# A change to a kernel

A Trainium2 kernel in raw Bass. Each change is traced through the code before it is run; then its result is given, and at the end why.

## The inputs

From the reference program:

~~~python
D_MODEL = 1024
BATCH = 1
SEQ = 1024
DEPTH = 1
D_MIX = D_MODEL
RWKV_HEAD = 64
RWKV_HEADS = 8
RWKV_WIDTH = RWKV_HEADS * RWKV_HEAD
DECAY_LORA = 64
ICLR_LORA = 64
GATE_LORA = 128
MLA_HEADS = 8
MLA_NOPE = 64
MLA_ROPE = 32
MLA_V = 64
MLA_WIDTH = MLA_HEADS * MLA_V
Q_LORA = 384
KV_LORA = 256
ROPE_BASE = 10000.0
ATTN_BLOCK = 128
D_FF = 4 * D_MODEL
ALPHA = (2 * DEPTH) ** 0.25
BETA = (8 * DEPTH) ** -0.25
LN_EPS = 1e-5
RMS_EPS = 1e-6
GN_EPS = 64e-5
RWKV_SPLITS = [RWKV_WIDTH, RWKV_WIDTH, RWKV_WIDTH, DECAY_LORA, ICLR_LORA, GATE_LORA]
MLA_SPLITS = [Q_LORA, KV_LORA, MLA_ROPE]
RWKV_COLS = sum(RWKV_SPLITS)
MLA_COLS = sum(MLA_SPLITS)
IN_COLS = RWKV_COLS + MLA_COLS
kernel_name = "hymba_rwkv7_mla_deepnorm_layer"
_drawn_inputs = setup_inputs
def setup_inputs(seed: int = 0) -> dict:
    key = jax.random.key(seed)
    ks = jax.random.split(key, 26)
    f32 = jnp.float32
    nrm = lambda k, shape, s: jax.random.normal(k, shape, f32) * s
    L = DEPTH
    x = jax.random.normal(ks[0], (BATCH, SEQ, D_MODEL), f32)
    offset = jax.random.randint(ks[1], (BATCH, 1), 0, 4096, dtype=jnp.int32)
    positions = (offset + jnp.arange(SEQ, dtype=jnp.int32)[None, :]).astype(jnp.int32)
    return {
        "x": x,
        "positions": positions,
        "w_in": nrm(ks[2], (L, D_MODEL, IN_COLS), D_MODEL ** -0.5),
        "shift_mu": jax.random.uniform(ks[3], (L, RWKV_COLS), f32),
        "decay_w0": jax.random.uniform(ks[4], (L, RWKV_WIDTH), f32, -5.0, 1.0),
        "decay_w2": nrm(ks[5], (L, DECAY_LORA, RWKV_WIDTH), 0.1),
        "iclr_a0": nrm(ks[6], (L, RWKV_WIDTH), 0.5),
        "iclr_a2": nrm(ks[7], (L, ICLR_LORA, RWKV_WIDTH), 0.1),
        "gate_g2": nrm(ks[8], (L, GATE_LORA, RWKV_WIDTH), GATE_LORA ** -0.5),
        "k_k": 0.85 + nrm(ks[9], (L, RWKV_WIDTH), 0.05),
        "k_a": 1.0 + nrm(ks[10], (L, RWKV_WIDTH), 0.05),
        "r_k": nrm(ks[11], (L, RWKV_HEADS, RWKV_HEAD), 0.1),
        "lnx_g": 1.0 + nrm(ks[12], (L, RWKV_WIDTH), 0.1),
        "lnx_b": nrm(ks[13], (L, RWKV_WIDTH), 0.01),
        "q_norm_g": 1.0 + nrm(ks[14], (L, Q_LORA), 0.1),
        "w_uq": nrm(ks[15], (L, Q_LORA, MLA_HEADS * (MLA_NOPE + MLA_ROPE)), Q_LORA ** -0.5),
        "kv_norm_g": 1.0 + nrm(ks[16], (L, KV_LORA), 0.1),
        "w_ukv": nrm(ks[17], (L, KV_LORA, MLA_HEADS * (MLA_NOPE + MLA_V)), KV_LORA ** -0.5),
        "w_out": nrm(ks[18], (L, D_MIX, D_MODEL), BETA * D_MIX ** -0.5),
        "ln1_g": 1.0 + nrm(ks[19], (L, D_MODEL), 0.1),
        "ln1_b": nrm(ks[20], (L, D_MODEL), 0.01),
        "w_ffn1": nrm(ks[21], (L, D_MODEL, D_FF), D_MODEL ** -0.5),
        "w_ffn2": nrm(ks[22], (L, D_FF, D_MODEL), BETA * D_FF ** -0.5),
        "ln2_g": 1.0 + nrm(ks[23], (L, D_MODEL), 0.1),
        "ln2_b": nrm(ks[24], (L, D_MODEL), 0.01),
    }
def setup_inputs(seed=0):
    import zlib
    import numpy as np
    out = dict(_drawn_inputs(seed))
    spreads = {}
    factors = {'decay_w2': 5.632,
     'k_k': 61.592,
     'k_a': 17.667,
     'lnx_g': 8.275,
     'lnx_b': 64.0,
     'q_norm_g': 8.0,
     'kv_norm_g': 7.917,
     'ln1_b': 5.671,
     'ln2_b': 5.711}
    for name, (base, spread) in spreads.items():
        noise = np.random.default_rng([zlib.crc32(name.encode()), seed]).standard_normal(out[name].shape)
        drawn = base * np.exp(spread * noise) if base else spread * noise
        out[name] = __import__('jax').numpy.asarray(drawn.astype(out[name].dtype))
    for name, factor in factors.items():
        out[name] = (out[name] * factor).astype(out[name].dtype)
    return out
~~~

## The kernel

This version passes the check below. Parts that the changes do not touch are left out, as marked.

~~~python
from contextlib import ExitStack
import numpy as np
import concourse.bass as bass
from concourse import mybir
ALU = mybir.AluOpType
ACT = mybir.ActivationFunctionType
F32 = mybir.dt.float32
F32R = mybir.dt.float32r
I32 = mybir.dt.int32
AX_X = mybir.AxisListType.X
P = 128
D = 1024
S = 1024
KT = D // P
TT = S // P
HALF = 512
# ... lines 17 to 60 left out
    def wait(self, n=None):
# ... lines 62 to 73 left out
def sems(nc, ctx, *names):
    return [ctx.enter_context(nc.semaphore(n)) for n in names]
def project3(nc, outs, w_hi, w_lo, r_hi, r_lo, tiles):
    for kt in range(tiles):
        for n, (w, r) in enumerate(((w_hi, r_hi), (w_hi, r_lo), (w_lo, r_hi))):
# ... lines 79 to 96 left out
        last = nc.tensor.matmul(out[:, c, tt, :], square[:, tt * P:(tt + 1) * P], ones_block[:, 0:P:HD],
                                start=True, stop=True)
# ... lines 99 to 113 left out
def input_projection(nc, mem, k, t, x, w_in, positions):
    x_tok = mem.at("x_tok", 38 + 48, [P, TT, D])
    x_hi = mem.at("xT_hi", 118, [P, KT, S], F32R)
    x_lo = mem.at("xT_lo", 150, [P, KT, S], F32R)
    w_raw = [mem.at(f"win_raw{j}", 182 + 4 * j, [P, KT, P]) for j in range(2)]
    w_hi = [mem.at(f"win_hi{j}", 190 + 4 * j, [P, KT, P], F32R) for j in range(2)]
    w_lo = [mem.at(f"win_lo{j}", 198 + 4 * j, [P, KT, P], F32R) for j in range(2)]
    hT, cols, ident, ps = k.hT, k.cols, k.ident, k.ps
# ... lines 122 to 175 left out
    with ExitStack() as ctx:
        consts_in, cols_in, xT_ready, xhi_done, xlo_done, keep_done = sems(
# ... lines 178 to 180 left out
        w_split = sems(nc, ctx, "a_w_split0", "a_w_split1")
        w_whi = sems(nc, ctx, "a_w_hi0", "a_w_hi1")
        slab_mm = sems(nc, ctx, "a_slab_mm0", "a_slab_mm1")
# ... lines 184 to 203 left out
        def _(sp):
# ... lines 205 to 213 left out
            sp.dma_start(pos[:], positions.to_broadcast([P, S])).then_inc(pos_in, 16)
            def load(j, n):
                if n < TRIPS:
                    sp.wait_ge(w_split[j], n)
                    sp.dma_start(w_raw[j][:], w_in[2 * PAIR[n] + j]).then_inc(w_in_sem[j], 16)
            def slab_leaves(j, n):
                if n >= FIRST_ROT:
                    sp.wait_ge(h_mixed[j], n + 1)
                    slab = 2 * PAIR[n] + j
                    dst = k.r_d[:, slab - T_R, :] if slab < T_K else k.v_d[:, slab - T_V, :]
                    sp.dma_start(dst, rotating[j][:]).then_inc(slab_out[j], 16)
            def later_weights():
                sp.wait_ge(a_mm, RT)
                sp.wait_ge(decayed, 2 * RT)
                sp.wait_ge(cum_out, 16 * RT)
                sp.wait_ge(low_mm, RT - 1)
                sp.wait_ge(beta_out[0], 16 * RT // 2)
                for src, at, raw in ((t["w_uq"], slice(HD, HD + ROPE), k.w_rot[0]),
                                     (t["w_ukv"], slice(0, HD), k.w_key[0])):
                    heads = src[:, :, :, at].rearrange("h p c n -> p c h n")
                    for c in range(heads.shape[1]):
                        sp.dma_start(raw[:, c, :, :], heads[:, c, :, :]).then_inc(up_in, 16)
            load(0, 1)
            for n in range(TRIPS):
                c = n - FIRST_C
                if n:
                    slab_leaves(1, n - 1)
                load(1, n + 1)
                if n == 0:
                    sp.dma_start(w_lora[:], t["w_lora"]).then_inc(lora_in, 16)
                    sp.dma_start(chunk_mask[:], t["chunk_mask"]).then_inc(lora_in, 16)
                if 0 < c <= RT:
                    sp.wait_ge(keys_decayed, c)
                    sp.dma_start(k.kk_d[:, c - 1, :], all_of(kk)).then_inc(kk_out, 16)
                    sp.wait_ge(beta_ready, c)
                    sp.dma_start(k.beta_d[:, c - 1, :], all_of(beta[(c - 1) % 2])).then_inc(beta_out[(c - 1) % 2], 16)
                if 0 <= c < RT:
                    sp.wait_ge(cum_done, c + 1)
                    sp.dma_start(k.cum_d[:, c, :], all_of(cum)).then_inc(cum_out, 16)
                slab_leaves(0, n)
                load(0, n + 2)
                if n == FIRST_C:
                    sp.wait_ge(rotated, 1)
                    for j in range(4):
                        for i, part in enumerate((pe32, sw32)):
                            sp.dma_start(k.trig_d[i, 32 * j:32 * j + 32, :], trig[part, :]).then_inc(trig_out, 16)
                if n == TRIPS - 1:
                    later_weights()
                if 0 <= c < RT:
                    sp.wait_ge(blend_done, c + 1)
                    sp.dma_start(k.key_d[:, c, :], hT[:, T_K + c, :]).then_inc(key_out, 16)
                if 0 < c <= RT:
                    sp.wait_ge(low_ready, c)
                    for p in range(2):
                        sp.dma_start(matrices(k.low_d)[c - 1, :, p].rearrange("m r j -> r m j"), low[own[p], :, :])\
                            .then_inc(low_out, 16)
            sp.wait_ge(low_mm, RT)
            sp.wait_ge(beta_out[1], 16 * RT // 2)
            heads = t["w_ukv"][:, :, :, HD:P].rearrange("h p c n -> p c h n")
            for c in range(KVLT):
                sp.dma_start(k.w_val[0][:, c, :, :], heads[:, c, :, :]).then_inc(val_in, 16)
            slab_leaves(1, TRIPS - 1)
            for j in range(2):
                sp.wait_ge(slab_out[j], 16 * (TRIPS - FIRST_ROT))
                sp.wait_ge(beta_out[j], 16 * RT // 2)
            sp.wait_ge(kk_out, 16 * RT)
            sp.wait_ge(key_out, 16 * RT)
            sp.wait_ge(low_out, 32 * RT)
            sp.wait_ge(trig_out, 16 * 8)
        @block.tensor
        def _(pe):
            mm = nc.tensor.matmul
            pe.wait_ge(consts_in, 16)
            for g in range(2):
                for tt in range(4):
                    pe.wait_ge(x_in[4 * g + tt], 16)
                    for kt in range(KT):
                        if g and tt == 0:
                            pe.wait_ge(xlo_done, kt + 1)
                        last = nc.tensor.transpose(ps[:, kt, tt * P:(tt + 1) * P],
# ... lines 294 to 301 stand in the diff
                    if kt == at:
                        between()
                    for i, (w, r) in enumerate(((w_hi, x_hi), (w_hi, x_lo), (w_lo, x_hi))):
                        for b in range(2):
                            last = mm(ps[:, 2 * j + b, :], w[j][:, kt, :], r[:, kt, b * HALF:(b + 1) * HALF],
                                      start=kt == 0 and i == 0, stop=kt == KT - 1 and i == 2)
                last.then_inc(slab_mm[j], 1)
            def latent_sums():
                pe.wait_ge(init, 1)
                for n in range(2):
                    pe.wait_ge(summed, n + 1)
                    for b in range(2):
                        last = mm(ps[:, 4 + 2 * n + b, :], ones[:], square[:, n, b * HALF:(b + 1) * HALF],
                                  start=True, stop=True)
                    last.then_inc(sum_mm, 1)
            def key_sums(cs, j, n):
                def go():
                    pe.wait_ge(h_mixed[j], n)
                    pe.wait_ge(ones_in, 16)
                    for c in cs:
                        pe.wait_ge(keys_squared, c + 1)
                        head_stats(nc, sums(c), key_square[c], k.ones_block, c).then_inc(keys_summed, 1)
                return go
            def lora(c):
                if c == 0:
                    pe.wait_ge(lora_in, 32)
                    pe.wait_ge(tanh_done, 1)
                    pe.wait_ge(rooted, 2)
                if c >= 1:
                    pe.wait_ge(logw_done, c)
                    pe.wait_ge(rate_done, c)
                    pe.wait_ge(kk_done, c)
                if c >= 2:
                    pe.wait_ge(low_ready, c - 1)
                for i, (bank, done) in enumerate(((Z, z_mm), (A_, a_mm))):
                    for b in range(2):
                        last = mm(ps[:, bank + b, :], w_lora[:, i, c * P:(c + 1) * P],
                                  hT[:, T_WA, b * HALF:(b + 1) * HALF], start=True, stop=True)
                    last.then_inc(done, 1)
            def spread_norm(c):
                pe.wait_ge(rate_done, c + 1)
                pe.wait_ge(wide_done, c + 1)
                spread_stats(nc, [ps[:, W, :], ps[:, W + 1, :]], wide, ident).then_inc(spread, 1)
            def low_products(c):
                pe.wait_ge(logw_done, min(c + 2, RT))
                pe.wait_ge(keys_decayed, c + 1)
                pe.wait_ge(beta_ready, c + 1)
                for m in range(NC_):
                    for rows in own:
                        last = mm(flat(X)[rows, m * CH:(m + 1) * CH], beta[c % 2][rows, m, :], kk[rows, m, :],
                                  start=True, stop=True)
                last.then_inc(low_mm, 1)
            for n in range(TRIPS):
                c = n - FIRST_C
                if 0 <= c < RT:
# ... lines 357 to 363 stand in the diff
                if n == 3:
                    latent_sums()
                if 0 < c <= RT:
                    low_products(c - 1)
                if 0 <= c < RT:
                    spread_norm(c)
                if n == 6:
                    pe.wait_ge(keys_rooted, RT)
                if n in (4, 5):
                    slab(n, 1, 4, key_sums((n - 4,), 0, n + 1))
                else:
                    slab(n, 1)
            pe.wait_ge(latents_lo, QLT + KVLT)
            for done, (w, at, tiles) in enumerate(((k.w_rot, Z, range(QLT)), (k.w_key, A_, range(QLT, QLT + KVLT)))):
                pe.wait_ge(up_lo, done + 1)
                if at == Z:
                    pe.wait_ge(low_ready, RT)
                else:
                    pe.wait_ge(kk_done, RT)
                up_product(nc, (ps[:, at, :], ps[:, at + 1, :]), w, 0, k.lat_hi, k.lat_lo, tiles)
        @block.scalar
        def _(act):
            A = nc.scalar.activation
            for n in range(2 * KT):
                g, kt = divmod(n, KT)
                act.wait_ge(xT_ready, n + 1)
                A(x_hi[:, kt, g * HALF:(g + 1) * HALF], ps[:, kt, :], ACT.Copy).then_inc(xhi_done, 1)
            act.wait_ge(keep_done, 1)
            def evict(n, j):
                act.wait_ge(slab_mm[j], n + 1)
                if n > FIRST_ROT:
                    act.wait_ge(slab_out[j], 16 * (n - FIRST_ROT))
                slab = 2 * PAIR[n] + j
                A(place(n, j), flat(2 * j), ACT.Identity, scale=keep[:, slab:slab + 1]).then_inc(h_scaled[j], 1)
            def key_squares(c):
                act.wait_ge(h_mixed[c % 2], 5 + c // 2)
                if c == 1:
                    act.wait_ge(keys_summed, 1)
                if c == 2:
                    act.wait_ge(latents_lo, QLT + KVLT)
                A(key_square[c][:], hT[:, T_K + c, :], ACT.Square, scale=cols[:, C_KK + c:C_KK + c + 1])\
                    .then_inc(keys_squared, 1)
            def key_root(c):
                act.wait_ge(keys_summed, c + 1 if c < 2 else RT)
                A(norm[:, c, :, :], sums(c)[:, c, :, :], ACT.Sqrt).then_inc(keys_rooted, 1)
            def round_latents(cs):
                for c in cs:
                    act.wait_ge(normed, c + 1)
                    A(k.lat_hi[c][:], hT[:, T_CQ + c, :], ACT.Copy).then_inc(latents_hi, 1)
            def rates(c):
                act.wait_ge(z_mm, c + 1)
                if c == 0:
                    act.wait_ge(normed, QLT)
                    act.wait_ge(rotated, 1)
                if c == 1:
                    act.wait_ge(spread, 1)
                    act.wait_ge(keys_summed, 2)
                if c >= 2:
                    act.wait_ge(low_out, 32 * (c - 1))
                    act.wait_ge(beta_out[c % 2], 16 * (c // 2))
                A(all_of(logw), flat(Z), ACT.Sigmoid, bias=cols[:, C_W0 + c:C_W0 + c + 1]).then_inc(logw_done, 1)
                act.wait_ge(a_mm, c + 1)
                A(all_of(beta[c % 2]), flat(A_), ACT.Sigmoid, bias=cols[:, C_A0 + c:C_A0 + c + 1]).then_inc(rate_done, 1)
                act.wait_ge(rate_done, c + 1)
                if c:
                    act.wait_ge(beta_ready, c)
                A(rate[:], all_of(beta[c % 2]), ACT.Identity, scale=cols[:, C_KA + c:C_KA + c + 1],
                  bias=keep_a[:, c:c + 1]).then_inc(key_rate, 1)
            def decays(c):
                act.wait_ge(cum_done, c + 1)
                if c:
                    act.wait_ge(keys_decayed, c)
                A(decay[:], cum[:], ACT.Exp, scale=-EXP_M05).then_inc(decayed, 1)
            def undecays(c):
                act.wait_ge(blend_done, c + 1)
                A(undecay[:], cum[:], ACT.Exp, scale=EXP_M05).then_inc(decayed, 1)
            evict(0, 0)
            evict(0, 1)
            evict(1, 0)
            evict(1, 1)
# ... lines 444 to 500 left out
        def _(dve):
# ... lines 502 to 505 left out
            def split(j, n):
                if n < TRIPS:
                    dve.wait_ge(w_in_sem[j], 16 * (n + 1))
                    split2(nc, dve, w_raw[j][:], w_hi[j][:], w_lo[j][:], w_whi[j], n + 1, w_split[j])
# ... lines 510 to 624 left out
            for g in range(2):
                cut = slice(g * HALF, (g + 1) * HALF)
                for kt in range(KT):
                    dve.wait_ge(xhi_done, g * KT + kt + 1)
                    V.tensor_tensor(x_lo[:, kt, cut], ps[:, kt, :], x_hi[:, kt, cut].bitcast(F32), ALU.subtract)\
                        .then_inc(xlo_done, 1)
# ... lines 631 to 676 left out
def mla(nc, mem, k, t):
    input_projection(nc, mem, k, t, *k.layer_in)
    hT, ident, ones, ps = k.hT, k.ident, k.ones, k.ps
# ... lines 680 to 775 left out
    with ExitStack() as ctx:
# ... lines 777 to 886 left out
        def _(pe):
            mm = nc.tensor.matmul
            def left(name):
# ... lines 890 to 892 left out
                elif kind == "rot":
# ... lines 894 to 908 left out
            def values(i, banks):
                for b in range(2):
                    at = slice((2 * i + b) * P, (2 * i + b + 1) * P)
                    for c in range(KVLT):
                        for n, (r, w) in enumerate(((lat_hi, w_val[1]), (lat_lo, w_val[1]), (lat_hi, w_val[2]))):
                            last = mm(ps[:, banks[b], :], r[QLT + c][:, at],
# ... lines 915 to 936 left out
            def s_item(h, qt):
                z = h % SETS
                if qt == S_ORDER[0]:
# ... lines 940 to 942 left out
                    elif h:
                        rows_out(h)
                q = q_hi[z][0:96, qt * P:(qt + 1) * P]
                for n, b in enumerate(BANKS[qt]):
# ... lines 947 to 950 left out
                    last = mm(ps[:, b, 0:width], q, k_hi[z][0:96, keys], start=True, stop=not diag)
                    if diag:
                        last = mm(ps[:, b, width - P:width], causal_r[:], ident_r[:], start=False, stop=True)
                    last.then_inc(item[b], 1)
            def m_item(h):
                for b in range(2):
# ... lines 957 to 959 left out
                    for n in range(4):
                        last = mm(ps[0:1, b, n * P:(n + 1) * P], top_r[:, 4 * b + n:4 * b + n + 1], ident_r[:],
                                  start=True, stop=True)
                    last.then_inc(item[b], 1)
            def st(h, kt):
# ... lines 965 to 970 left out
                for b in range(2):
# ... lines 972 to 978 left out
                    for n, (kk, qq) in enumerate(((k_hi, q_hi), (k_hi, q_lo), (k_lo, q_hi))):
                        last = mm(out, kk[z][0:97, keys], qq[z][0:97, q], start=n == 0, stop=n == 2 and not diag)
                    if diag:
                        last = mm(out[:, 0:P], ident_r[:], causal_r[:], start=False, stop=True)
                last.then_inc(st_ready, 1)
            def pv(h, kt):
# ... lines 985 to 988 left out
                for b in range(2):
# ... lines 990 to 992 left out
                    last = mm(ps[:, O[b], lo - b * HALF:HALF], pair[:, 64 * (h % 2):64 * (h % 2) + P],
                              probs[kt % 3][:, lo:(b + 1) * HALF], start=kt == 0, stop=kt == (3, 7)[b])
                last.then_inc(pv_done, 1)
            def sweep(h, more):
                turns = LATE_TURNS if h + 1 in LATE else TURNS
                def turn(what):
# ... lines 999 to 1002 left out
                    elif what == "m":
# ... lines 1004 to 1262 left out
        last = nc.tensor.matmul(outs[tt // 4][:, at:at + P], wide[:, tt * P:(tt + 1) * P], ident[:], start=True, stop=True)
# ... lines 1264 to 1270 left out
def rwkv_chunks(nc, mem, k):
    ident, ps = k.ident, k.ps
# ... lines 1273 to 1310 left out
    with ExitStack() as ctx:
# ... lines 1312 to 1345 left out
        def _(pe):
            mm = nc.tensor.matmul
            def rhs_step(n):
# ... lines 1349 to 1354 left out
                for c in range(RT):
                    for p in range(2):
                        mm(ps[own[p], B_RY, cols(c)], ks[q][own[p], c, A_, :], v_tok[q][own[p], c, :],
                           start=True, stop=False)
                    for p in range(2):
                        last = mm(ps[own[p], B_RY, cols(c)], kk_all[own[p], c, now(n)], state[q][own[p], c, :],
                                  start=False, stop=True)
                last.then_inc(rhs_mm, 1)
            def sa_step(n):
                pe.wait_ge(rhs_ready, n + 1)
                pe.wait_ge(xt_up, n + 1)
                for c in range(RT):
                    for p in range(2):
                        last = mm(ps[own[p], B_SA, cols(c)], inv_t[n % 3][own[p], c, :], rhs[own[p], c, :],
                                  start=True, stop=True)
                last.then_inc(sa_mm, 1)
            def state_step(n):
# ... lines 1372 to 1374 left out
                for c in range(RT):
                    for p in range(2):
                        mm(ps[own[p], B_SA, cols(c)], bk_tok[q][own[p], K, c, :], v_tok[q][own[p], c, :],
                           start=True, stop=False)
                    for p in range(2):
                        last = mm(ps[own[p], B_SA, cols(c)], bk_tok[q][own[p], B, c, :], u[own[p], c, :],
                                  start=False, stop=True)
                last.then_inc(s_mm, 1)
            def y_step(n):
                q, a = n % 2, n % 3
                for c in range(RT):
                    for p in range(2):
                        mm(ps[own[p], B_RY, cols(Y0 + c)], state[q][own[p], c, :], rd[a][own[p], c, :],
                           start=True, stop=False)
                    for p in range(2):
                        mm(ps[own[p], B_RY, cols(Y0 + c)], v_tok[q][own[p], c, :], ks[q][own[p], c, R, :],
                           start=False, stop=False)
                    for p in range(2):
                        last = mm(ps[own[p], B_RY, cols(Y0 + c)], u[own[p], c, :], bs[q][own[p], c, :],
                                  start=False, stop=True)
                last.then_inc(y_mm, 1)
            def scores_step(m):
# ... lines 1397 to 1401 left out
                for c in range(RT):
                    for p in range(2):
                        mm(ps[own[p], B_KS, cols(2 * c + A_)], kd[q][own[p], c, :], kk_all[own[p], c, now(m)],
                           start=True, stop=True)
                    for p in range(2):
                        mm(ps[own[p], B_KS, cols(2 * c + R)], kd[q][own[p], c, :], rd[a][own[p], c, :],
                           start=True, stop=True)
                    for p in range(2):
                        last = mm(ps[own[p], B_B, cols(c)], beta[own[p], c, now(m)], rd[a][own[p], c, :],
                                  start=True, stop=True)
                last.then_inc(scores_mm, 1)
            def transposes(m):
# ... lines 1414 to 1419 left out
                for c in range(RT):
                    for p in range(2):
                        mm(ps[own[p], B_BKT, cols(B * RT + c)], beta[own[p], c, now(m)], k.eye[own[p], :],
                           start=True, stop=True)
                    for p in range(2):
                        mm(ps[own[p], B_BKT, cols(K * RT + c)], kd[q][own[p], c, :], k.eye[own[p], :],
# ... lines 1426 to 1430 left out
                for c in range(RT):
                    for p in range(2):
                        last = mm(ps[own[p], B_V, cols(c)], hT[own[p], T_V + c, now(m)], centre[own[p], :],
                                  start=True, stop=True)
                last.then_inc(tr_done, 1)
            def product(bank, lhsT, rhs_of, at=0):
                for c in range(RT):
                    for p in range(2):
                        last = mm(ps[own[p], bank, cols(at + c)], lhsT[own[p], c, :], rhs_of[own[p], c, :],
# ... lines 1440 to 1512 left out
        def _(dve):
# ... lines 1514 to 1553 left out
            def last_head_split(n):
# ... lines 1555 to 1558 left out
                elif n == 1:
# ... lines 1560 to 1607 left out
def mix_ffn(nc, mem, k, t, out):
    ps, x1, ident = k.ps, k.x1, k.ident
# ... lines 1610 to 1617 left out
    w_hi = mem.at("wout_hi", 126, [P, KT, D], F32R)
    w_lo = mem.at("wout_lo", 158, [P, KT, D], F32R)
# ... lines 1620 to 1628 left out
    x_hi, x_lo = k.x1T_hi, k.x1T_lo
# ... lines 1630 to 1642 left out
    MOVING = {
        "p1": (lambda kt: x_hi[:, kt, LO], lambda kt: x_lo[:, kt, LO]),
        "p2": (lambda kt: x_hi[:, HK + kt, LO], lambda kt: x_lo[:, HK + kt, LO]),
        "p3": (lambda kt: x_hi[:, HK + kt, HI], lambda kt: x_lo[:, HK + kt, HI]),
        "p4": (lambda kt: t_hi[4][:, kt, :], lambda kt: t_lo[4][:, kt, :]),
        "p5": (lambda kt: x_hi[:, kt, HI], lambda kt: x_lo[:, kt, HI]),
# ... lines 1649 to 1696 left out
    READ = {"p1": 1, "p6": 1, "p7": 2, "p5": 4, "p3": 5, "p2": 6, "p4": 7}
# ... lines 1698 to 1739 left out
    banks = lambda b, n: ps[:, b:b + n, :]
    with ExitStack() as ctx:
        x_in, rows_in, init, w_whi, w_split, mix_mm, mixed, var_done, sd_done, scaled, normed, last_normed = sems(
# ... lines 1743 to 1771 left out
        def _(sp):
# ... lines 1773 to 1775 left out
            for i in range(AHEAD, KT):
                sp.wait_ge(w_split, i - AHEAD + 1)
# ... lines 1778 to 1809 left out
            sp.wait_ge(w_split, KT)
# ... lines 1811 to 1884 left out
        def _(pe):
            def products(tt, kts):
                tok, bank = slice(tt * P, (tt + 1) * P), mix_bank(tt)
                for kt in kts:
                    y_hi, y_lo = y(kt)
                    for n, (a, w) in enumerate(((y_hi, w_hi), (y_hi, w_lo), (y_lo, w_hi))):
# ... lines 1891 to 1926 left out
            def early(i):
                pe.wait_ge(w_split, i + 1)
# ... lines 1929 to 1945 left out
            def plain(u, i, cut, kts):
                if cut == LO:
                    right = lambda kt: (x_hi[:, kt, LO], x_lo[:, kt, LO])
                else:
                    right = lambda kt: (t_hi[4][:, kt, :], t_lo[4][:, kt, :]) if kt < HK else (x_hi[:, kt, HI], x_lo[:, kt, HI])
# ... lines 1951 to 1989 left out
            for c in range(RT):
# ... lines 1991 to 1996 left out
                pe.wait_ge(w_split, 5 + c)
# ... lines 1998 to 2054 left out
            for u in range(PLAIN, NU):
                for name in ORDER:
# ... lines 2057 to 2059 left out
                    elif 4 <= n < 8:
                        pe.wait_ge(relu0, n + 1)
                    elif n >= 8:
# ... lines 2063 to 2096 left out
        def _(act):
# ... lines 2098 to 2105 left out
            def squares(h, c):
# ... lines 2107 to 2109 left out
                elif h:
                    act.wait_ge(spread, RT - 1 + c)
                A(square[c % 2][:], y_all[:, c, half[h]], ACT.Square).then_inc(sq_done, 1)
            def out_high(i):
                if i >= AHEAD:
                    act.wait_ge(w_in[i % AHEAD], 16 * (i // AHEAD))
                A(w_hi[:, W_ORDER[i], :], w_raw[i % AHEAD][:], COPY).then_inc(w_whi, 1)
# ... lines 2117 to 2165 left out
            for kt in range(KT):
                act.wait_ge(xlo_ready, kt + 1)
                A(xt_raw[:, kt, :], ps[:, kt % 4, :], COPY).then_inc(xraw_done, 1)
                A(x_hi[:, kt, LO], ps[:, kt % 4, :], COPY).then_inc(xlow_hi, 1)
# ... lines 2170 to 2173 left out
            def second_half(kt):
# ... lines 2175 to 2178 left out
                A(x_hi[:, HK + kt, HI], ps[:, b22_bank(kt), :], COPY).then_inc(b22_hi, 1)
            def high_t(n, kt):
                made = {1: t1_made, 2: t2_made, 3: t3_made, 4: t4_made}[n]
                src = {1: b12_raw[:, kt, :], 2: xt_raw[:, kt, :], 3: t3_raw[:, kt, :], 4: xt_raw[:, HK + kt, :]}[n]
                dst = x_hi[:, kt, HI] if n == 1 else t_hi[n][:, kt, :]
# ... lines 2184 to 2266 left out
        def _(dve):
# ... lines 2268 to 2278 left out
            def out_low(i):
                dve.wait_ge(w_whi, i + 1)
                V.tensor_tensor(w_lo[:, W_ORDER[i], :], w_raw[i % AHEAD][:], w_hi[:, W_ORDER[i], :].bitcast(F32), ALU.subtract)\
                    .then_inc(w_split, 1)
# ... lines 2283 to 2356 left out
            for tt in range(2, TT):
                if tt == TT - 1:
                    for kt in range(KT):
                        dve.wait_ge(xraw_done, kt + 1)
                        dve.wait_ge(xlow_hi, kt + 1)
                        V.tensor_tensor(x_lo[:, kt, LO], xt_raw[:, kt, :], x_hi[:, kt, LO].bitcast(F32), ALU.subtract)\
# ... lines 2363 to 2380 left out
            def second_half(kt):
# ... lines 2382 to 2385 left out
                V.tensor_tensor(x_lo[:, HK + kt, HI], ps[:, b22_bank(kt), :], x_hi[:, HK + kt, HI].bitcast(F32), ALU.subtract)\
                    .then_inc(b22_lo, 1)
                V.tensor_tensor(t3_raw[:, kt, :], ps[:, b22_bank(kt), :], b12_raw[:, kt, :], ALU.subtract).then_inc(t3_made, 1)
            def low_t(n, kt):
                src = {1: b12_raw[:, kt, :], 2: xt_raw[:, kt, :], 3: t3_raw[:, kt, :], 4: xt_raw[:, HK + kt, :]}[n]
                hi, lo = (x_hi[:, kt, HI], x_lo[:, kt, HI]) if n == 1 else (t_hi[n][:, kt, :], t_lo[n][:, kt, :])
# ... lines 2392 to 2471 left out
            def read(i):
# ... lines 2473 to 2479 left out
                elif i == 3:
# ... lines 2481 to 2484 left out
                elif i == 4:
# ... lines 2486 to 2543 left out
        def _(pool):
            G = nc.gpsimd
            step = k.pool_steps.on(pool)
            def sums(u):
# ... lines 2548 to 2551 left out
                elif u == 3:
# ... lines 2553 to 2671 left out
        k.ps = ctx.enter_context(nc.psum_tensor("banks", [P, 8, HALF], F32))
# ... lines 2673 to 2680 left out
def lay_out(i):
# ... lines 2682 to 2685 left out
    last = np.concatenate([np.zeros((D, HD), np.float32), pe, pe[:, swap]], axis=1)
# ... lines 2687 to 2705 left out
    merge = np.stack([m for mm in merge for m in (mm, mm.T)], axis=1).astype(np.int32)
# ... lines 2707 to 2730 left out
~~~

## The check

Each version is built for the chip and then run in the instruction-level simulator with its race detector on. The run must end, and the outputs must be finite and agree with the reference within bounds. A version can fail by a data race, a semaphore race, a deadlock, NaN or inf, wrong values, a read of memory that it has not written, or a refusal by the build. The simulator fills memory that was never written with NaN and refuses most reads of bytes that still belong to an earlier tile.

## Change 1, to the kernel above

~~~diff
--- before.py
+++ after.py
@@ -294,8 +294,15 @@
                                                    x_tok[:, 4 * g + tt, kt * P:(kt + 1) * P], ident[:])
                         if tt == 3:
                             last.then_inc(xT_ready, 1)
-            pe.wait_ge(xlo_done, 2 * KT)
-            pe.wait_ge(xhi_done, 2 * KT)
+            def first_slab():
+                pe.wait_ge(w_split[0], 1)
+                for b in range(2):
+                    for kt in range(KT):
+                        pe.wait_ge(xlo_done, KT * b + kt + 1 if b else max(kt + 1, KT + 1))
+                        for i, (w, r) in enumerate(((w_hi, x_hi), (w_hi, x_lo), (w_lo, x_hi))):
+                            last = mm(ps[:, b, :], w[0][:, kt, :], r[:, kt, b * HALF:(b + 1) * HALF],
+                                      start=kt == 0 and i == 0, stop=kt == KT - 1 and i == 2)
+                last.then_inc(slab_mm[0], 1)
             def slab(n, j, at=None, between=None):
                 pe.wait_ge(w_split[j], n + 1)
                 for kt in range(KT):
@@ -357,7 +364,9 @@
                     lora(c)
                 if n in (5, 6):
                     pe.wait_ge(keys_rooted, n - 4)
-                if n == 6:
+                if n == 0:
+                    first_slab()
+                elif n == 6:
                     slab(n, 0, 5, key_sums((2, 3), 1, 6))
                 else:
                     slab(n, 0)
~~~

### Trace

**Step 1. The diff, hunk by hunk.**
- Hunk 1 removes `pe.wait_ge(xlo_done, 2 * KT)` and `pe.wait_ge(xhi_done, 2 * KT)`, which stood between the transposes and the first slab.
- Hunk 1 also adds `first_slab()`. It waits on `w_split[0]` and on staged values of `xlo_done`, reads `w_hi[0]`, `w_lo[0]`, `x_hi` and `x_lo`, writes PSUM banks 0 and 1, and increments `slab_mm[0]` once.
- Hunk 2 calls `first_slab()` at n = 0 in place of `slab(0, 0)`. The `n == 6` branch becomes an `elif`, and the other trips are unchanged.

**Step 2. Arithmetic of the new loop.** KT = 8. The old slab took kt outside and b inside. The new one takes b outside, so bank 0 gets 24 matmuls and then bank 1 gets 24. In each bank `start` is true only at kt = 0, i = 0, and `stop` only at kt = 7, i = 2. Each bank holds one group of 512 fp32 columns over 128 partitions, so the accumulation is the same sum. Operands, shapes and dtypes match those in `slab`. The order of kt and i within a bank is the same too, so the values do not change if the inputs are ready.

**Step 3. The count of `slab_mm[0]`.** The old call incremented it once at n = 0, and so does `last.then_inc(slab_mm[0], 1)`. That `last` is the final matmul of bank 1. The Trainium skill's TensorE page says matmuls complete in program order, so bank 0 is also finished by then. `evict(0, 0)` waits for `slab_mm[0]` at 1 and reads `flat(0)`, banks 0 and 1. Trip 1 wants 2 and gets it from `slab(1, 0)`. The count agrees.

**Step 4. Who produces `xlo_done`?** The vector engine runs, for g = 0, 1 and kt = 0..7:
`dve.wait_ge(xhi_done, g * KT + kt + 1)`
`V.tensor_tensor(x_lo[:, kt, cut], ps[:, kt, :], x_hi[:, kt, cut].bitcast(F32), ALU.subtract)`.
Each one increments `xlo_done`. Value 8 g + kt + 1 therefore means that bank kt of round g has been read by the vector engine. The scalar engine's `A(x_hi[...], ps[:, kt, :], ACT.Copy)` on the same bank is covered as well, because the subtract waits for `xhi_done`. The removed `xhi_done` wait is thus carried by `xlo_done` wherever the matching `xlo_done` value is awaited.

**Step 5. Are the operands ready for b = 0?** The wait is `max(kt + 1, KT + 1)`: kt = 0 gives max(1, 9) = 9, kt = 4 gives max(5, 9) = 9, kt = 7 gives max(8, 9) = 9. It is always 9. The matmuls read columns 0 to 511 of `x_hi` and `x_lo`, the g = 0 half, complete at 8. Every read is ordered.

**Step 6. Are the operands ready for b = 1?** The wait is 8 + kt + 1: 9 at kt = 0, 13 at kt = 4, 16 at kt = 7. The matmul at kt reads columns 512 to 1023 of row kt, written by the subtract that brings the semaphore to exactly 8 + kt + 1. These reads are ordered too.

**Step 7. Is bank 0 free when b = 0 writes it?** Its last use before is the g = 1, kt = 0 transposes, read by the scalar copy n = 8 and the subtract that makes `xlo_done` 9. The first matmul into `ps[:, 0, :]` waits for 9. Bank 0 is closed by `max(kt + 1, KT + 1)`, whose second term serves just that.

**Step 8. Is bank 1 free when b = 1 writes it?** At b = 1, kt = 0, the wait is `KT * b + kt + 1` = 9, and the matmul with `start=True` writes `ps[:, 1, :]`. Bank 1 still holds the g = 1, kt = 1 transposes. Its readers are scalar copy n = 9, which makes `xhi_done` 10, and the subtract that makes `xlo_done` 10. A wait for 9 covers neither.

The largest `xlo_done` the tensor queue has awaited before is also 9: the transposes wait for up to 8, and b = 0 for 9. The wait for 10 comes at b = 1, kt = 1, after three matmuls have written bank 1. The 24 matmuls of b = 0 take time, but time is not an order. Here, between two engines with no drain or barrier between the accesses, it takes a semaphore wait, and none printed before this write covers the second reader of bank 1.

**Step 9. Can `w_split[0]` supply the order?** `pe.wait_ge(w_split[0], 1)` is met by `split(0, 0)` on the vector engine. If that call stood after the g loop, its increment would follow all sixteen subtracts on a strict FIFO queue, and bank 1 would be safe. If it stands before or early in the loop, it orders nothing about bank 1. The first calls of `split` are in left-out lines (510 to 624, or 631 to 676), so this cannot be settled from the print. The printed loop itself, from `for g in range(2)` to the `xlo_done` increment, contains no split. The removed lines awaited `xlo_done` separately from `w_split`, which would have been redundant had the split followed the loop. The staged waits for 9 to 16 would likewise gain nothing then. Both hint at an early split, without proving it.

**Step 10. What would the overlap do?** The tensor write and the vector or scalar read touch the same bank and all quadrants. The Trainium skill's PSUM page calls this a collision, reported as an error, with wrong data for the reader. A late read would also see slab products instead of transposed x, spoiling `x_hi` or `x_lo` at kt = 1. In usual timing the subtract finishes long before, so values may well be right while the accesses remain unordered.

**Step 11. Slab (0, 1) and later slabs.** `slab(0, 1)` writes banks 2 and 3 after `w_split[1]`. `first_slab` ended with a wait for 16 at b = 1, kt = 7, so all banks and all of `x_hi` and `x_lo` are released to the tensor queue. Every later trip inherits the same wait.

**Step 12. Can it deadlock?** The values 9 to 16 come from transposes of g = 1, issued earlier on the tensor queue, whose waits go up to 8. The scalar engine finishes its sixteen copies before `evict(0, 0)`, and the printed subtracts wait only for `xhi_done`. `load(0, 1)` waits for `w_split[0]` at 1, as before. No cycle appears.

**Step 13. Waits against semaphore ambiguity.** All of `xlo_done` comes from one in-order engine, one step each. A wait for 9 can only be met by the ninth subtract. Nothing is cleared in this block.

**Step 14. Weighing.** Operands, flags, counts and later slabs hold. The one open place is the kt = 0 step of b = 1, whose three matmuls write bank 1 at `xlo_done` 9, while the readers of that bank end at 10. Only a late `split(0, 0)` could cover it, and the printed code points to an early one. The forecast is a data race on PSUM bank 1 between the tensor engine's write and the g = 1, kt = 1 reads. Wrong values rank behind it, since they need an unlikely delay.

Verdict before the run: it fails with a data race (chance of passing: 30 in 100).

### Result

The version failed with a data race.

~~~text
PsumBankConflict: PSUM bank conflict (core 0): PE WRITE(banks) and the earlier Activation READ(banks) both use PSUM bank 1, partitions 0-31, and nothing orders them: the earlier instruction is Activation instruction #10 and engine PE is only synchronized with Activation instructions through #9.
Prior Instruction I-1682 : ACT Activation wait:S[a_xT_ready]>=10 out=[dt.float32r@xT_hi_86_set+1536:[[8192, 128], [1, 512]]] in=[dt.float32@banks_set+512:[[4096, 128], [1, 512]], 0, 1, 0] func=ActivationFunctionType.Copy  update:S[a_xhi_done]++1
Current Instruction I-402 :  PE Matmult wait:S[a_xlo_done]>=9 out=[dt.float32@banks_set+512:[[4096, 128], [1, 512]]] in=[dt.float32r@xT_hi_86_set+512:[[8192, 128], [1, 512]], dt.float32r@win_hi0_90_set:[[1024, 128], [1, 128]]] start_tensor_calc=True stop_tensor_calc=False tile_size=(128, 128) tile_position=(0, 0) 
~~~

## Trying a fix

Step 8 already found this. The PE write is the `start=True` matmul of b = 1, kt = 0 into bank 1, waiting for `a_xlo_done` >= 9. The Activation read is the `xT_hi` copy at `a_xT_ready` >= 10, whose subtract makes the count 10.

~~~diff
--- before.py
+++ after.py
@@ -299,5 +299,5 @@
                 for b in range(2):
                     for kt in range(KT):
-                        pe.wait_ge(xlo_done, KT * b + kt + 1 if b else max(kt + 1, KT + 1))
+                        pe.wait_ge(xlo_done, max(KT * b + kt + 1, KT + b + 1))
                         for i, (w, r) in enumerate(((w_hi, x_hi), (w_hi, x_lo), (w_lo, x_hi))):
                             last = mm(ps[:, b, :], w[0][:, kt, :], r[:, kt, b * HALF:(b + 1) * HALF],
~~~

The waits become 9 throughout b = 0, then 10, 10, 11 up to 16 for b = 1. Count 10 follows both readers of bank 1, and each wait still covers the operand row. The vector engine reaches 10 without needing the slab, so no deadlock appears. Later slabs still inherit 16. The remaining risk is an unseen conflict in left-out lines that the first fault hid, which weighs little. Chance of passing: 93 in 100.

The patched version passed the check.

The run confirms that a wait for 10 at b = 1, kt = 0 restores the order, and that the check meets no second fault; the patched version was not run on a chip. The patch cures the fault with no more order than bank 1 needs. It holds the three kt = 0 matmuls of b = 1 behind both readers of bank 1, the scalar copy and the subtract.

## Why change 1 failed

The deciding rule is the Trainium skill's PSUM page: different engines' accesses to one bank and quadrant must be kept apart by semaphores. Before the change, the removed wait for `xlo_done` at `2 * KT` freed all eight banks before any slab matmul. On a chip, an overlap would raise `PSUM_COLLISION` and could spoil the copy or subtract of row kt = 1. Twenty-four matmuls run first, which makes a real overlap less likely but does not exclude it.

The trace in hindsight. The forecast was right, and step 8 decided it. Step 9 rested on left-out lines: it guessed from the removed and staged waits that the split comes early. The message settles that doubt as far as it matters, since after the `w_split[0]` wait the tensor engine still lacked the order it needed with the scalar engine. Step 10's remark that the subtract finishes "long before" is timing, not run. The pass of the patched version, which changes only this wait, supports steps 2, 3, 5, 6, 7, 11 and 12 under the simulator.

To carry over. When one wait for everything is replaced by staged waits, check the first write to each reused buffer or PSUM bank against the last readers of its old contents, as well as the operands: here the wait at b = 1, kt = 0 fitted row 0 of x, but the bank written was bank 1.
